# Three-pass float32r score matmuls for the last mLSTM head: query/key convolution outputs kept as high and low parts

A Trainium2 kernel in Tile, reviewed for correctness before it was run.

## The reference

~~~python
import jax, jax.numpy as jnp
from jax import lax
import numpy as np
D_MODEL = 1024
BATCH = 1
SEQ = 512
DEPTH = 1
D_MIX = 2 * D_MODEL
D_ML = D_MIX // 2
N_ML_HEADS = 4
ML_HEAD_DIM = D_ML // N_ML_HEADS
QK_CONV = 4
ML_CHUNK = 128
D_CV = D_MIX - D_ML
CV_KERNEL = 31
N_IN = 2 * D_ML + D_ML + D_ML + 2 * N_ML_HEADS + 2 * D_CV
D_FF = ((8 * D_MODEL // 3 + 127) // 128) * 128
FFN_KERNEL = 3
N_MOD = 6
EPS = 1e-6
kernel_name = "hymba_style_mlstm_conformer_convffn_block"
def rms_norm(x, g):
    xf = x.astype(jnp.float32)
    y = xf * lax.rsqrt(jnp.mean(xf * xf, axis=-1, keepdims=True) + EPS)
    return (y * g.astype(jnp.float32)).astype(x.dtype)
def layer_norm(x, g, b):
    xf = x.astype(jnp.float32)
    mu = jnp.mean(xf, axis=-1, keepdims=True)
    var = jnp.mean(jnp.square(xf - mu), axis=-1, keepdims=True)
    y = (xf - mu) * lax.rsqrt(var + EPS)
    return (y * g.astype(jnp.float32) + b.astype(jnp.float32)).astype(x.dtype)
def causal_dwconv(x, w, b):
    K, C = w.shape
    y = lax.conv_general_dilated(
        x, w[:, None, :].astype(x.dtype), window_strides=(1,), padding=[(K - 1, 0)],
        dimension_numbers=("NWC", "WIO", "NWC"), feature_group_count=C)
    return y + b
def mlstm_chunkwise(q, k, v, i_pre, f_pre):
    Bsz, S, H, Dh = q.shape
    L = ML_CHUNK
    nc = S // L
    def chunks(t):
        t = t.astype(jnp.float32).reshape((Bsz, nc, L, H) + t.shape[3:])
        return jnp.moveaxis(t, (1, 3), (0, 2))
    qc = chunks(q)
    kc = chunks(k) * (Dh ** -0.5)
    vc = chunks(v)
    ic = chunks(i_pre)
    lfc = jax.nn.log_sigmoid(chunks(f_pre))
    causal = jnp.tril(jnp.ones((L, L), dtype=bool))
    def step(carry, inp):
        C, n, m = carry
        q_, k_, v_, i_, lf_ = inp
        b = jnp.cumsum(lf_, axis=-1)
        dmat = jnp.where(causal, b[..., :, None] - b[..., None, :] + i_[..., None, :], -jnp.inf)
        m_t = jnp.maximum(b + m[..., None], jnp.max(dmat, axis=-1))
        w_inter = jnp.exp(b + m[..., None] - m_t)
        scores = jnp.einsum("bhtd,bhsd->bhts", q_, k_) * jnp.exp(dmat - m_t[..., None])
        num = (w_inter[..., None] * jnp.einsum("bhtd,bhde->bhte", q_, C)
               + jnp.einsum("bhts,bhse->bhte", scores, v_))
        den = w_inter * jnp.einsum("bhtd,bhd->bht", q_, n) + jnp.sum(scores, axis=-1)
        h = num / jnp.maximum(jnp.abs(den), jnp.exp(-m_t))[..., None]
        b_last = b[..., -1]
        g = b_last[..., None] - b + i_
        m_new = jnp.maximum(b_last + m, jnp.max(g, axis=-1))
        decay = jnp.exp(b_last + m - m_new)
        kw = k_ * jnp.exp(g - m_new[..., None])[..., None]
        C = decay[..., None, None] * C + jnp.einsum("bhsd,bhse->bhde", kw, v_)
        n = decay[..., None] * n + jnp.sum(kw, axis=2)
        return (C, n, m_new), h
    init = (jnp.zeros((Bsz, H, Dh, Dh), jnp.float32),
            jnp.zeros((Bsz, H, Dh), jnp.float32),
            jnp.zeros((Bsz, H), jnp.float32))
    _, h = lax.scan(step, init, (qc, kc, vc, ic, lfc))
    return jnp.moveaxis(h, (0, 2), (1, 3)).reshape(Bsz, S, H, Dh)
def setup_inputs(seed: int = 0) -> dict:
    key = jax.random.key(seed)
    ks = jax.random.split(key, 24)
    def nrm(k, shape, scale):
        return jax.random.normal(k, shape, jnp.float32) * scale
    def gain(k, shape):
        return 1.0 + nrm(k, shape, 0.05)
    Ly = DEPTH
    fbias = jnp.linspace(3.0, 6.0, N_ML_HEADS, dtype=jnp.float32)[None, :] + nrm(ks[9], (Ly, N_ML_HEADS), 0.1)
    return {
        "x": nrm(ks[0], (BATCH, SEQ, D_MODEL), 1.0),
        "c": nrm(ks[1], (BATCH, D_MODEL), 1.0),
        "ada_w": nrm(ks[2], (Ly, D_MODEL, N_MOD * D_MODEL), 0.5 * D_MODEL ** -0.5),
        "ada_b": nrm(ks[3], (Ly, N_MOD * D_MODEL), 0.02),
        "mix_pre_g": gain(ks[4], (Ly, D_MODEL)),
        "mix_post_g": gain(ks[5], (Ly, D_MODEL)),
        "w_in": nrm(ks[6], (Ly, D_MODEL, N_IN), D_MODEL ** -0.5),
        "qk_conv_w": nrm(ks[7], (Ly, QK_CONV, 2 * D_ML), QK_CONV ** -0.5),
        "qk_conv_b": nrm(ks[8], (Ly, 2 * D_ML), 0.02),
        "igate_b": nrm(ks[10], (Ly, N_ML_HEADS), 0.1),
        "fgate_b": fbias,
        "ml_norm_g": gain(ks[11], (Ly, D_ML)),
        "cv_dw_w": nrm(ks[12], (Ly, CV_KERNEL, D_CV), CV_KERNEL ** -0.5),
        "cv_dw_b": nrm(ks[13], (Ly, D_CV), 0.02),
        "cv_ln_g": gain(ks[14], (Ly, D_CV)),
        "cv_ln_b": nrm(ks[15], (Ly, D_CV), 0.02),
        "w_out": nrm(ks[16], (Ly, D_MIX, D_MODEL), D_MIX ** -0.5),
        "ffn_pre_g": gain(ks[17], (Ly, D_MODEL)),
        "ffn_post_g": gain(ks[18], (Ly, D_MODEL)),
        "ffn_up": nrm(ks[19], (Ly, D_MODEL, 2 * D_FF), D_MODEL ** -0.5),
        "ffn_conv_w": nrm(ks[20], (Ly, FFN_KERNEL, 2 * D_FF), FFN_KERNEL ** -0.5),
        "ffn_conv_b": nrm(ks[21], (Ly, 2 * D_FF), 0.02),
        "ffn_down": nrm(ks[22], (Ly, D_FF, D_MODEL), D_FF ** -0.5),
    }
def reference(x, c, ada_w, ada_b, mix_pre_g, mix_post_g, w_in, qk_conv_w, qk_conv_b,
              igate_b, fgate_b, ml_norm_g, cv_dw_w, cv_dw_b, cv_ln_g, cv_ln_b, w_out,
              ffn_pre_g, ffn_post_g, ffn_up, ffn_conv_w, ffn_conv_b, ffn_down):
    Bsz, S, _ = x.shape
    H, Dh = N_ML_HEADS, ML_HEAD_DIM
    cond = jax.nn.silu(c)
    for l in range(DEPTH):
        mod = cond @ ada_w[l] + ada_b[l]
        sh1, sc1, g1, sh2, sc2, g2 = jnp.split(mod[:, None, :], N_MOD, axis=-1)
        u = rms_norm(x, mix_pre_g[l]) * (1.0 + sc1) + sh1
        proj = u @ w_in[l]
        qk_raw, v, o_pre, gates, glu = jnp.split(
            proj, [2 * D_ML, 3 * D_ML, 4 * D_ML, 4 * D_ML + 2 * H], axis=-1)
        qk = jax.nn.silu(causal_dwconv(qk_raw, qk_conv_w[l], qk_conv_b[l]))
        q, k = jnp.split(qk, 2, axis=-1)
        heads = lambda t: t.reshape(Bsz, S, H, Dh)
        h = mlstm_chunkwise(heads(q), heads(k), heads(v),
                            gates[..., :H] + igate_b[l], gates[..., H:] + fgate_b[l])
        h = rms_norm(h, ml_norm_g[l].reshape(H, Dh)).reshape(Bsz, S, D_ML)
        h = (h * jax.nn.sigmoid(o_pre.astype(jnp.float32))).astype(x.dtype)
        a, gt = jnp.split(glu, 2, axis=-1)
        y = causal_dwconv(a * jax.nn.sigmoid(gt), cv_dw_w[l], cv_dw_b[l])
        y = jax.nn.silu(layer_norm(y, cv_ln_g[l], cv_ln_b[l]))
        mix = jnp.concatenate([h, y], axis=-1) @ w_out[l]
        x = x + g1 * rms_norm(mix, mix_post_g[l])
        u = rms_norm(x, ffn_pre_g[l]) * (1.0 + sc2) + sh2
        up = causal_dwconv(u @ ffn_up[l], ffn_conv_w[l], ffn_conv_b[l])
        a, gt = jnp.split(up, 2, axis=-1)
        f = (jax.nn.silu(gt) * a) @ ffn_down[l]
        x = x + g2 * rms_norm(f, ffn_post_g[l])
    return x
_drawn_inputs = setup_inputs
def setup_inputs(seed=0):
    import zlib
    import numpy as np
    out = dict(_drawn_inputs(seed))
    spreads = {}
    factors = {'mix_pre_g': 3.764,
     'mix_post_g': 3.507,
     'qk_conv_b': 64.0,
     'igate_b': 200.0,
     'ml_norm_g': 5.96,
     'cv_dw_b': 6.54,
     'cv_ln_g': 4.35,
     'cv_ln_b': 22.314,
     'ffn_pre_g': 3.004,
     'ffn_post_g': 3.99,
     'ffn_conv_b': 7.391}
    for name, (base, spread) in spreads.items():
        noise = np.random.default_rng([zlib.crc32(name.encode()), seed]).standard_normal(out[name].shape)
        drawn = base * np.exp(spread * noise) if base else spread * noise
        out[name] = __import__('jax').numpy.asarray(drawn.astype(out[name].dtype))
    for name, factor in factors.items():
        out[name] = (out[name] * factor).astype(out[name].dtype)
    return out
~~~

## The kernel before

This version passed the check below.

Parts that the change does not touch are left out, as marked.

~~~python
from contextlib import ExitStack, contextmanager
import numpy as np
import concourse.bass as bass
import concourse.tile as tile
from concourse import mybir
from concourse._compat import with_exitstack
from concourse.masks import make_identity
F32 = mybir.dt.float32
F32R = mybir.dt.float32r
BF16 = mybir.dt.bfloat16
AF = mybir.ActivationFunctionType
ALU = mybir.AluOpType
PSUM = bass.MemoryType.PSUM
P = 128
D = 1024
T = 512
KT = D // P
NT = T // P
H = 4
DH = 256
DFF = 2816
NF = DFF // P
CK = 31
LATER = 100000
EPS = 1e-6
SLOTS = 36
SIDES = 2
ADAS = 2
SIDE = 5
WARM = (8, 8, 8, 0, 6)
FROM_START = 5
CVS = 4
WSLOTS = 20
RAWS = 2
VEC = {}
# ... lines 36 to 43 left out
NVEC = _n
PLAIN = [*range(8, 16), 6, 7]
NP = len(PLAIN)
PAIRS = 3
@with_exitstack
def decoder_layer(ctx, tc, w_glu0, x, c, adaT, vecs, w_glu, w_qko, w_v0, w_vo, w_mq, w_out, w_up, w_down, out):
    nc = tc.nc
    V, S, G, PE = nc.vector, nc.scalar, nc.gpsimd, nc.tensor
    const = ctx.enter_context(tc.tile_pool(name="const", bufs=1))
    slots = ctx.enter_context(tc.tile_pool(name="slots", bufs=SLOTS))
    sides = ctx.enter_context(tc.tile_pool(name="sides", bufs=SIDES))
    wpool = ctx.enter_context(tc.tile_pool(name="wpool", bufs=WSLOTS))
    raws = ctx.enter_context(tc.tile_pool(name="raws", bufs=RAWS))
    upool = ctx.enter_context(tc.tile_pool(name="upool", bufs=1))
    dram = ctx.enter_context(tc.tile_pool(name="dram", bufs=1, space=bass.MemoryType.DRAM))
    adas = ctx.enter_context(tc.tile_pool(name="adas", bufs=ADAS))
    small = ctx.enter_context(tc.tile_pool(name="small", bufs=6))
    psum = ctx.enter_context(tc.tile_pool(name="psum", bufs=1, space=PSUM))
    early_pool = tc.tile_pool(name="early", bufs=2)
    early_raws = early_pool.__enter__()
    @contextmanager
    def in_order():
# ... lines 66 to 70 left out
        for ins in traced[a:]:
            if ins.engine in (V.engine, S.engine, G.engine):
                if ins.engine in last:
                    tc.add_manual_dep(ins, last[ins.engine].name, mybir.DependencyInfo(mybir.DependencyClass.NoSync, mybir.DependencyReason.DATA),
                                      reason="program order")
                last[ins.engine] = ins
    def slot(name, dt=F32):
        return slots.tile([P, T], dt, tag="t", name=name)
    def side(name):
        return sides.tile([P, 4 * T], F32, tag="sd", name=name)
# ... lines 81 to 83 left out
    def mmbank(name):
        return psum.tile([P, T], F32, tag="mm", bufs=4, name=name)
    def atbank(name):
        return psum.tile([P, T], F32, tag="at", bufs=2, name=name)
    cspool = tc.tile_pool(name="cspool", bufs=1, space=PSUM)
    cps = cspool.__enter__().tile([P, D], F32, name="cps")
    cvpool = []
    def cvbank(name):
        return cvpool[0].tile([P, T], F32, tag="cv", name=name)
    ident = const.tile([P, P], F32, name="ident")
    make_identity(nc, ident)
    ones = const.tile([P, P], F32, name="ones")
    V.memset(ones, 1.0)
    tri = const.tile([P, P], F32, name="tri")
    G.affine_select(out=tri, in_=ones, pattern=[[1, P]], compare_op=ALU.is_ge, fill=0.0, base=0, channel_multiplier=-1)
    cmask = const.tile([P, P], F32, name="cmask")
    V.memset(cmask, 0.0)
    G.affine_select(out=cmask, in_=cmask, pattern=[[1, P]], compare_op=ALU.is_ge, fill=1e30, base=0, channel_multiplier=-1)
    zero = const.tile([P, 1], F32, name="zero")
    V.memset(zero, 0.0)
    mhalf = const.tile([P, NT], F32, name="mhalf")
    V.memset(mhalf, -0.5)
    vec = const.tile([P, NVEC], F32, name="vec")
    cb = const.tile([P, D], F32, name="cb")
    crow = [slot(f"crow{hf}") for hf in range(2)]
    xjunks = [slot(f"xjunk{hf}") for hf in range(2)]
    for hf, eng in ((0, V), (1, G)):
        eng.memset(crow[hf], 0.0)
    for _ in range(FROM_START):
        PE.matmul(cps[:, :P], ones, ones, start=True, stop=True)
    for hf in range(2):
        nc.sync.dma_start(xjunks[hf][:1, :], c[hf * T : (hf + 1) * T].rearrange("(a n) -> a n", a=1))
    xn = [[slot(f"xn{tt}_{hf}") for hf in range(2)] for tt in range(NT)]
    def x_load(tts):
        for tt in tts:
# ... lines 119 to 121 left out
    FIRST = VEC["mix_pre_g"][1]
# ... lines 123 to 128 left out
    first_silu = const.tile([P, 1], F32, name="first_silu")
# ... lines 130 to 134 left out
    mod = const.tile([P, 48], F32, name="mod")
    spare = []
    cvw = const.tile([P, CK * KT], F32, name="cvw")
    ghalf = const.tile([P, KT], F32, name="ghalf")
    nhalf = const.tile([P, KT], F32, name="nhalf")
    ada_rows = {}
    def ada_load(i):
# ... lines 142 to 144 left out
        elif 30 <= i < 32:
            if i % 2 == 0:
                spare.append(side(f"ada_{i}"))
            r = spare[-1][:, (i % 2) * D : (i % 2 + 1) * D]
        elif i in (34, 35):
            r = (wide1 if i == 34 else wide2)[:, :D]
        else:
            r = adas.tile([P, D], F32, tag="ada", name=f"ada_{i}")
        ada_rows[i] = r
        return nc.scalar.dma_start(r, adaT[i])
    def ada_sum(i):
        junk = small.tile([P, D], BF16, tag="junk", bufs=1, name=f"junk_{i}")
# ... lines 157 to 164 left out
    def w_split(src, name, pool=None, tag="w", eng=None):
        n = src.shape[1]
        pool = pool or wpool
        hi = pool.tile([P, T], F32R, tag=tag, name=f"{name}h")
        lo = pool.tile([P, T], F32R, tag=tag, name=f"{name}l")
        last_hi[0] = S.activation(hi[:, :n], src, AF.Copy)
        last_w[0] = (eng or G).tensor_tensor(out=lo[:, :n], in0=src, in1=hi[:, :n].bitcast(F32), op=ALU.subtract)
        return hi, lo
    def w_load(view, name, pool=None, tag="w", eng=None):
        n = view.shape[1]
        r = raws.tile([P, 2048], F32, tag="raw", name=name)
        nc.sync.dma_start(r[:, :n], view)
        return [w_split(r[:, a : min(a + T, n)], f"{name}_{a}", pool, tag, eng) for a in range(0, n, T)]
    def blk(pieces, b):
        hi, lo = pieces[b // 4]
        a = (b % 4) * P
        return hi[:, a : a + P], lo[:, a : a + P]
    def mm3(ps, a, b, start, stop, again=False):
        for i, (l, r) in enumerate(((a[0], b[0]), (a[0], b[1]), (a[1], b[0]))):
            PE.matmul(ps, l, r, start=start and i == 0, stop=stop and i == 2, skip_group_check=again)
# ... lines 185 to 194 left out
    def rms_part(ps, n, scale, name):
        m = n // P
        t = small.tile([P, NT], F32, tag="rt", name=f"{name}_t")
        V.tensor_scalar(out=t[:, :m], in0=ps[:, :m], scalar1=scale, scalar2=EPS, op0=ALU.mult, op1=ALU.add)
        r = small.tile([P, NT], F32, tag="rr", name=f"{name}_r")
        G.tensor_tensor(out=r[:, :m], in0=t[:, :m], in1=mhalf[:, :m], op=ALU.pow)
        return r
    RD = float(D) ** 0.5
    first = []
    def first_load(k):
        r = (raws if k % 4 < 2 else early_raws).tile([P, 2048], F32, tag="raw", name=f"ada{k}")
        for i in range(2):
            for a in range(0, D, T if k == 0 and i else D):
                n = T if k == 0 and i else D
                nc.sync.dma_start(r[:, i * D + a : i * D + a + n], adaT[2 * k + i, :, a : a + n])
        first.append(r)
    first_load(0)
    nc.sync.dma_start(vec[:, :FIRST], vecs[:, :FIRST])
# ... lines 213 to 226 left out
    ccol = const.tile([P, NT], F32, name="ccol")
# ... lines 228 to 234 left out
    for tt in range(NT):
        xsq = small.tile([P, 2], F32, tag="adap", name=f"xsq{tt}")
        V.scalar_tensor_tensor(out=xjunks[1], in0=xn[tt][1], scalar=1.0, in1=xn[tt][1], op0=ALU.mult, op1=ALU.mult, accum_out=xsq[:, 1:])
        S.activation(xjunks[0], xn[tt][0], AF.Square, accum_out=xsq[:, :1])
        xs = small.tile([P, 2], F32, tag="gsk", name=f"xs{tt}")
# ... lines 240 to 246 left out
        G.tensor_tensor(out=xs[:, 1:], in0=xs[:, :1], in1=mhalf[:, :1], op=ALU.pow)
        xss.append(xs)
        if tt == 1:
            V.tensor_copy(ccol, xT_ps[4][:, 3 * P : 3 * P + NT])
    for d in range(NT):
        PE.matmul(shift0, first[0][:, D + d * P : D + (d + 1) * P], ccol[:, d : d + 1], start=d == 0, stop=d == NT - 1)
    bp1 = const.tile([P, KT], F32, name="bp1")
    G.tensor_scalar(out=bp1, in0=vcols("ada_b", 0, 2 * KT).rearrange("p (j two) -> p j two", two=2)[:, :, 0], scalar1=1.0, scalar2=None,
                    op0=ALU.add)
    g32 = const.tile([P, KT], F32, name="g32")
    G.tensor_scalar(out=g32, in0=vcols("mix_pre_g", 0, KT), scalar1=RD, scalar2=None, op0=ALU.mult)
    parts = {}
    def part_first():
        part, gsk = parts[0] = small.tile([P, 2], F32, tag="adap", name="adap0"), small.tile([P, 2], F32, tag="gsk", name="gsk0")
        for i, a in ((0, 0), (1, T)):
            junk = small.tile([P, D], BF16, tag="junk", bufs=1, name=f"junk0_{i}")
# ... lines 263 to 268 left out
    for _ in range(WARM[4]):
        turn_x(5, NT - 1)
    xr = [slot(f"xr{j}") for j in range(KT)]
    def x_out(j, eng):
        if eng is S:
            S.activation(xr[j], xT_ps[j], AF.Copy)
        else:
            V.tensor_copy(xr[j], xT_ps[j])
    def u_tiles(name):
        hi = upool.tile([P, KT, T], F32R, tag="uh", name=f"{name}h")
        lo = upool.tile([P, KT, T], F32R, tag="ul", name=f"{name}l")
        return hi, lo, [(hi[:, j, :], lo[:, j, :]) for j in range(KT)]
    _, _, u = u_tiles("u")
    def make_u(j, src, n, gs, sh, rb, hi, lo, name):
        t = slots.tile([P, T], F32, tag="t", name=f"{name}t")[:, :n]
# ... lines 284 to 292 left out
    def part_sum(k, i):
        if i == 0:
            parts[k] = small.tile([P, 2], F32, tag="adap", name=f"adap{k}"), small.tile([P, 2], F32, tag="gsk", name=f"gsk{k}")
        part = parts[k][0]
        junk = small.tile([P, D], BF16, tag="junk", bufs=1, name=f"junk{k}_{i}")
# ... lines 298 to 305 left out
    def w_rows(k):
        if k not in (2, 3):
            rows0[k] = adas.tile([P, D], F32, tag="ada", name=f"wglu0_{k}")
# ... lines 309 to 311 left out
    def w_part(k, a, n):
        wk.append(w_split(rows0[k][:, a : a + n], f"wglu0_{k}_{a}"))
    def glu_pass(ps, i, p):
        a, b = ((0, 0), (1, 0), (0, 1))[p]
        PE.matmul(ps, blk(wk, i)[a], u[k][b], start=k == 0 and p == 0, stop=k == KT - 1 and p == 1)
    for k in range(KT):
# ... lines 318 to 378 left out
        if k == 6:
            V.tensor_scalar(out=cvw, in0=vcols("cv_dw_w", 0, CK * KT), scalar1=0.5, scalar2=None, op0=ALU.mult)
            V.tensor_scalar(out=ghalf, in0=vcols("ml_norm_g", 0, KT), scalar1=0.5, scalar2=None, op0=ALU.mult)
            V.tensor_scalar(out=nhalf, in0=vcols("ml_norm_g", 0, KT), scalar1=-0.5, scalar2=None, op0=ALU.mult)
    S.activation(cb, cps, AF.Copy)
    opening.__exit__(None, None, None)
    for i, ps in enumerate(banks0):
# ... lines 386 to 388 left out
    vpool = ctx.enter_context(tc.tile_pool(name="vpool", bufs=2))
    cvs = ctx.enter_context(tc.tile_pool(name="cvs", bufs=CVS))
    cvpool.append(ctx.enter_context(tc.tile_pool(name="cvpool", bufs=2, space=PSUM)))
    cvx = [None] * KT
    gts = []
    mixq = {q: dram.tile([P, PAIRS * T], F32, tag=f"mixq{q}", name=f"mixq{q}") for q in range(1, 5)}
# ... lines 395 to 397 left out
    def mix_add(q, src):
        tc.cur_priority += LATER
        tc.add_manual_dep(G.dma_start(mixq[q], src, accum_op=ALU.add, max_dma_last_dim=2048).ins, last_w[0].ins.name,
# ... lines 401 to 409 left out
    def proj(ps, pieces, off):
        for k in range(KT):
            mm3(ps, blk(pieces, off + k), u[k], k == 0, k == KT - 1)
    for i in range(G0 // 2):
        glu_gate(i)
# ... lines 415 to 428 left out
    gz = const.tile([P, NT, 2 * H], F32, name="gz")
    GB = 2 * H
    def v_tile(h):
        dt = F32R if h == H - 1 else F32
        va = vpool.tile([P, 2 * T + 8], dt, tag="vh", name=f"v{h}").rearrange("p (c n) -> p c n", c=NT)
        V.tensor_copy(va[:, :, DH:], ones[:, None, :2].to_broadcast([P, NT, 2]))
        vs[h] = [va[:, cc, :] for cc in range(NT)]
        if h == H - 1:
            va = vpool.tile([P, 2 * T + 8], dt, tag="vh", name=f"vl{h}").rearrange("p (c n) -> p c n", c=NT)
            V.tensor_copy(va[:, :, DH:], zero[:, None, :].to_broadcast([P, NT, 2]))
            vl.extend(va[:, cc, :] for cc in range(NT))
    last_gz = [None]
    def make_v0():
        n = DH + GB
        wv = []
        for q in range(0, KT, 4):
            r = raws.tile([P, 2048], F32, tag="raw", name=f"wv0_{q}")
# ... lines 446 to 449 left out
        for tt, ps in enumerate(banks):
            ts = slice(tt * P, (tt + 1) * P)
            for k in range(KT):
                mm3(ps[:, :n], (u[k][0][:, ts], u[k][1][:, ts]), wv[k], k == 0, k == KT - 1)
            last_gz[0] = V.tensor_tensor(out=gz[:, tt, :], in0=ps[:, DH : DH + GB], in1=vcols("gate_b", 0, GB), op=ALU.add)
            S.activation(vs[0][tt][:, :DH], ps[:, :DH], AF.Copy)
    def part_of(two, tt):
        return two[tt // 2][:, (tt % 2) * DH : (tt % 2 + 1) * DH]
    def make_vo(h):
        w = []
        for q in range(2):
            r = raws.tile([P, 2048], F32, tag="raw", name=f"wvo{h}_{q}")
            nc.sync.dma_start(r, w_vo[h - 1, q])
            for a in range(0, 4 * T, T):
                w.append(w_split(r[:, a : a + T], f"wvo{h}_{q}_{a}"))
                if h > 1 and q == 1 and a == 0:
                    behind(last_hi[0], q_read[1])
        v_tile(h)
        gate = [slot(f"so{h}_{i}") for i in range(2)]
        heads[h][3].extend(gate)
        def some(tt, ps, ks):
            ts = slice(tt * P, (tt + 1) * P)
            for k in ks:
                mm3(ps, (u[k][0][:, ts], u[k][1][:, ts]), w[k], k == 0, k == KT - 1, True)
        def values_out(tt, ps):
            S.activation(vs[h][tt][:, :DH], ps[:, :DH], AF.Copy)
            if h == H - 1:
                V.tensor_tensor(out=vl[tt][:, :DH], in0=ps[:, :DH], in1=vs[h][tt][:, :DH].bitcast(F32), op=ALU.subtract)
            S.activation(part_of(gate, tt), ps[:, DH:], AF.Tanh, scale=0.5)
        for tt in range(NT if h < H - 1 else 2):
            ps = mmbank(f"vo{h}_{tt}")
            some(tt, ps, range(KT))
            values_out(tt, ps)
            yield
        if h == H - 1:
            both = [mmbank(f"vo{h}_{tt}") for tt in (2, 3)]
            for k in range(KT):
                for tt, ps in zip((2, 3), both):
                    some(tt, ps, [k])
                if k == KT // 2 - 1:
                    yield
            for tt, ps in zip((2, 3), both):
                values_out(tt, ps)
            yield
    def conv4(ps, i, name):
        t = slot(f"{name}c")
        w = lambda tap: vcol("qk_conv_w", tap * 16 + i)
        last_read[0] = S.activation(t, ps, AF.Identity, bias=vcol("qk_conv_b", i), scale=w(3))
        for d in range(1, 4):
            last_e[0] = V.scalar_tensor_tensor(out=t[:, d:], in0=ps[:, : T - d], scalar=w(3 - d), in1=t[:, d:], op0=ALU.mult, op1=ALU.add)
        last_silu[0] = S.activation(t, t, AF.Silu)
        return t
    last_silu = [None]
    q_silu, q_read, last_read = [None, None], [None, None], [None]
    hy = [None] * (2 * KT)
    heads = {}
    def head_load(h):
        pieces = []
        for part in range(2 if h else 3):
            pieces += w_load(w_qko[(2 * h + 1 if h else 0) + part], f"wqko{h}_{part}")
        heads[h] = (pieces, [], [], [])
    def head_proj(h, i):
        pieces, qs, ks, so = heads[h]
        ps = mmbank(f"qko{h}_{i}")
        proj(ps, pieces, i * KT)
        e = 2 * h + i % 2
        if i < 2:
            qs.append(conv4(ps, e, f"q{h}_{i}"))
            q_silu[i], q_read[i] = last_silu[0], last_read[0]
        elif i < 4:
            ks.append(conv4(ps, 8 + e, f"k{h}_{i}"))
        else:
            t = slot(f"so{h}_{i}")
            S.activation(t, ps, AF.Tanh, scale=0.5)
            so.append(t)
    last_lo = [None]
    last_e = [None]
    last_fac = [None]
    HT = T // 2
    left = [{} for _ in range(PAIRS)]
    def minus(out, a, b, eng=G):
        return eng.tensor_tensor(out=out, in0=a, in1=b, op=ALU.subtract)
    last_left = [None]
    def left_parts(h, t0, t1):
        z = left[h]
        c0, c1 = 2 * h, 2 * h + 1
        g0, g1, n0 = ghalf[:, c0 : c0 + 1], ghalf[:, c1 : c1 + 1], nhalf[:, c0 : c0 + 1]
        yx = slot(f"myx{h}")
        a11 = slot(f"ma{h}", F32R)
        S.activation(a11[:, :HT], t0[:, :HT], AF.Copy, scale=g0)
        S.activation(yx[:, HT:], t0[:, HT:], AF.Copy, scale=g0)
        S.activation(yx[:, :HT], t1[:, HT:], AF.Copy, scale=g1)
        hi, lo = slot(f"mh{h}", F32R), slot(f"ml{h}", F32R)
        S.activation(hi, t1, AF.Copy, scale=g1)
        z["14"], z["23"] = a, b = slot(f"ms14_{h}"), slot(f"ms23_{h}")
        mac = lambda out, t, g, other, op: V.scalar_tensor_tensor(out=out, in0=t, scalar=g, in1=other, op0=ALU.mult, op1=op)
        mac(a11[:, HT:], t0[:, :HT], g0, a11[:, :HT].bitcast(F32), ALU.subtract)
        mac(b[:, HT:], t0[:, :HT], g0, yx[:, HT:], ALU.subtract)
        mac(a[:, :HT], t0[:, HT:], g0, yx[:, :HT], ALU.subtract)
        last_lo[0] = mac(lo, t1, g1, hi.bitcast(F32), ALU.subtract)
        mac(b[:, :HT], t0[:, :HT], n0, a[:, :HT], ALU.add)
        last_left[0] = mac(a[:, HT:], t1[:, :HT], g1, b[:, :HT], ALU.add)
        z["11"] = a11[:, :HT], a11[:, HT:], 0
        z["12"], z["22"] = (hi, lo, 0), (hi, lo, HT)
        tc.cur_priority += LATER
        sums_split(h, "23", (slot(f"ms23h{h}", F32R), slot(f"ms23l{h}", F32R)))
        tc.cur_priority -= LATER
    def sums_split(p, which, home):
        src = left[p].pop(which)
        hi, lo = home
        S.activation(hi, src, AF.Copy)
        minus(lo, src, hi.bitcast(F32))
        for n, q in enumerate(which):
            left[p][f"s{q}"] = hi, lo, n * HT
    @contextmanager
    def urgent():
        tc.cur_priority -= LATER
        yield
        tc.cur_priority += LATER
    def attention(h, hbank=None):
        _, qs, ks, so = heads[h]
        if h == H - 1:
            eh = head_tiles("Eh", F32R)
            el.extend(head_tiles("El", F32R))
        for cc in range(NT):
            n = NS[cc]
            sp = atbank(f"s{h}_{cc}")
            for d in range(2):
                PE.matmul(sp[:, :n], ks[d][:, cc * P : (cc + 1) * P], qs[d][:, cc * P :], start=d == 0, stop=d == 1)
            last_e[0] = V.scalar_tensor_tensor(out=E[h][cc], in0=sp[:, :n], scalar=DH**-0.5, in1=E[h][cc], op0=ALU.mult, op1=ALU.mult)
            if h == H - 1:
                hi = eh[cc]
                S.activation(hi, E[h][cc], AF.Copy)
                (V if cc < 2 else G).tensor_tensor(out=el[cc], in0=E[h][cc], in1=hi.bitcast(F32), op=ALU.subtract)
            if cc in ((0, 2, 3) if h == 0 else (1, 3)):
                yield
        ssq = small.tile([P, NT], F32, tag="ssq", name=f"ssq{h}")
        dm = small.tile([P, NT], F32, tag="dm", name=f"dm{h}")
        hn = [slot(f"hn{h}_{i}") for i in range(2)]
        for tt in range(NT):
            o = atbank(f"o{h}_{tt}")
            for cc in range(tt + 1):
                a = (tt - cc) * P
                if h == H - 1:
                    mm3(o[:, : DH + 2], (eh[cc][:, a : a + P], el[cc][:, a : a + P]), (vs[h][cc], vl[cc]), cc == 0, cc == tt)
                    continue
                PE.matmul(o[:, : DH + 2], E[h][cc][:, a : a + P], vs[h][cc], start=cc == 0, stop=cc == tt)
            junk = small.tile([P, DH], BF16, tag="junk2", bufs=1, name=f"junko{h}_{tt}")
            hv = hn[tt // 2][:, (tt % 2) * DH : (tt % 2 + 1) * DH]
            S.activation(dm[:, tt : tt + 1], o[:, DH : DH + 1], AF.Abs)
            copied = S.activation(hv, o[:, :DH], AF.Copy)
            if tt == 1 and 0 < h < H - 1:
                behind(q_silu[1], copied)
            S.activation(junk, hv, AF.Square, accum_out=ssq[:, tt : tt + 1])
            if h and tt % 2:
                V.scalar_tensor_tensor(out=hn[tt // 2], in0=so[tt // 2], scalar=1.0, in1=hn[tt // 2], op0=ALU.add, op1=ALU.mult)
            if tt in (1, 2):
                yield
        rd = small.tile([P, NT], F32, tag="rd", name=f"rd{h}")
        fac = small.tile([P, NT], F32, tag="fac", name=f"fac{h}")
        V.tensor_tensor(out=dm, in0=dm, in1=em[:, :, h], op=ALU.max)
# ... lines 611 to 617 left out
        for tt in range(NT):
            hv = hn[tt // 2][:, (tt % 2) * DH : (tt % 2 + 1) * DH]
            if h == H - 1:
                S.activation(hv, hv, AF.Copy, scale=fac[:, tt : tt + 1])
                continue
            V.tensor_scalar(out=hv, in0=hv, scalar1=fac[:, tt : tt + 1], scalar2=rd[:, tt : tt + 1], op0=ALU.mult, op1=ALU.mult)
        yield
        turned_h = []
        for e in range(2):
# ... lines 627 to 630 left out
            if not h:
                V.scalar_tensor_tensor(out=tp, in0=so[e], scalar=1.0, in1=tp, op0=ALU.add, op1=ALU.mult)
            turned_h.append(tp)
            if h < PAIRS:
                if e:
                    left_parts(h, *turned_h)
                continue
            t, g = tp, ghalf[:, 2 * h + e : 2 * h + e + 1]
            hi, lo = slot(f"hh{h}_{e}", F32R), slot(f"hl{h}_{e}", F32R)
            S.activation(hi, t, AF.Copy, scale=g)
            last_lo[0] = V.scalar_tensor_tensor(out=lo, in0=t, scalar=g, in1=hi.bitcast(F32), op0=ALU.mult, op1=ALU.subtract)
            hy[2 * h + e] = (hi, lo)
    make_v0()
    mix_add(4, mixq[2])
    def g16(name):
        return const.tile([P, NT, H], F32, name=name)
# ... lines 647 to 657 left out
    OFF = [0, 512, 896, 1152]
    NS = [T - cc * P for cc in range(NT)]
    PLACE = [(0, 0), (1, 0), (2, 0), (1, 384)]
    def head_tiles(name, dt, three=None):
        three = three or [slots.tile([P, T], dt, tag="t", name=f"{name}{i}") for i in range(3)]
        return [three[s][:, a : a + n] for (s, a), n in zip(PLACE, NS)]
    E = [None] * H
    last_exp = [None]
    LO = 32
    Mhl = const.tile([P, T], F32R, name="Mhl")
    G.memset(Mhl.bitcast(F32), 0.0)
    pick = const.tile([P, H], F32R, name="pick")
# ... lines 670 to 672 left out
    def make_E(h):
        mb = atbank(f"Mb{h}")
        PE.matmul(mb, pick[:, h : h + 1].to_broadcast([P, P]), Mhl, start=True, stop=True)
        md = slot(f"Md{h}")
        V.tensor_tensor(out=md.rearrange("p (t m) -> p t m", t=NT), in0=mb.rearrange("p (t m) -> p t m", t=NT),
                        in1=cmask[:, None, :].to_broadcast([P, NT, P]), op=ALU.add)
        E[h] = head_tiles(f"E{h}", F32)
        for cc in range(NT):
            b = ga[:, cc, h : h + 1]
            S.activation(E[h][cc][:, :P], md[:, cc * P : (cc + 1) * P], AF.Exp, bias=b, scale=-1.0)
            if cc < NT - 1:
                last_exp[0] = S.activation(E[h][cc][:, P:], mb[:, (cc + 1) * P :], AF.Exp, bias=b, scale=-1.0)
    head_load(0)
    head_proj(0, 0)
# ... lines 687 to 693 left out
    V.tensor_tensor(out=ga, in0=gz[:, :, :H], in1=fv, op=ALU.subtract)
    S.activation(Fc, fv, AF.Copy)
    head_proj(0, 3)
    aps = atbank("aT")
    for tt in range(NT):
        PE.transpose(aps[:H, tt * P : (tt + 1) * P], ga[:, tt, :], ident)
    Mr = slot("Mr")[:H, :]
    V.tensor_tensor_scan(out=Mr, data0=aps[:H, :], data1=zero[:H, :].to_broadcast([H, T]), initial=0.0, op0=ALU.max, op1=ALU.max)
    S.activation(Mhl[:H, :], Mr, AF.Copy)
    V.tensor_tensor(out=Mhl[LO : LO + H, :], in0=Mr, in1=Mhl[:H, :].bitcast(F32), op=ALU.subtract)
    head_proj(0, 4)
# ... lines 705 to 713 left out
    RD = float(D) ** 0.5
    gains = const.tile([P, 4 * KT], F32, name="gains")
    rows_d = [dram.tile([D], F32, tag=f"row{i}", name=f"row_d{i}") for i in range(4)]
    last_sent = [None]
    def send_rows(a, n, queue=nc.scalar):
        ps = atbank(f"gT{a}")
        PE.transpose(ps[:n, :P], gains[:, a : a + n], ident)
        t = side(f"gTs{a}") if a == 3 * KT else slot(f"gTs{a}") if a == 0 else vpool.tile([P, 2 * T + 8], F32, tag="vh", name=f"gTs{a}")
# ... lines 722 to 733 left out
    x1_d = [[dram.tile([P, T], F32, tag=f"x1d{tt}_{hf}", name=f"x1d{tt}_{hf}") for hf in range(2)] for tt in range(NT)]
    def cvtile(name):
        return cvs.tile([P, T], F32, tag="cvs", name=name)
    def sq_sum(src, col, name):
        junk = small.tile([P, T], BF16, tag="junks", bufs=1, name=f"{name}junk")
        S.activation(junk, src, AF.Square, accum_out=col)
    last_factor = [None]
    def token_factor(sq, name):
        t = small.tile([P, 1], F32, tag="tt", name=f"{name}t")
        last_factor[0] = V.tensor_scalar(out=t, in0=sq[:, :1], scalar1=sq[:, 1:2], scalar2=D * EPS, op0=ALU.add, op1=ALU.add)
        r = small.tile([P, 1], F32, tag="tr", name=f"{name}r")
# ... lines 745 to 749 left out
    msq = const.tile([P, 2 * NT], F32, name="msq")
    mixa = [mmbank(f"mixa{tt}") for tt in range(NT)]
    def mix_plain(n, banks, w, tts, start=False):
        k = PLAIN[n]
        for tt in tts:
            mm3(banks[tt], (hy[k][0][:, tok(tt)], hy[k][1][:, tok(tt)]), w, start, n == NP - 1, True)
    def wo_load(n, m):
        r = raws.tile([P, 2048], F32, tag="raw", name=f"wo0_{n}")
# ... lines 758 to 770 left out
    def right_load(view, name, make=lambda name: raws.tile([P, 2048], F32, tag="raw", name=name)):
# ... lines 772 to 774 left out
    def right_split(loaded, pool=None, tag="w"):
        r, name = loaded
        return [w_split(r[:, p * T : (p + 1) * T], f"{name}_{p}", pool, tag) for p in range(PAIRS)]
    def mix_product(which, w, banks, p, start=False):
        hi, lo, off = left[p][which]
        for q, ps in enumerate(banks):
            ts = slice(off + q * P, off + (q + 1) * P)
            mm3(ps, (hi[:, ts], lo[:, ts]), w[p], start and p == 0, p == PAIRS - 1, True)
    last_kept = [None, None]
    def kept(banks, name):
        out = [cvtile(f"{name}{q}") for q in range(2)]
        last_kept[0] = S.activation(out[0], banks[0], AF.Copy)
        last_kept[1] = V.tensor_copy(out[1], banks[1])
        return out
    ys = [None] * KT
    ysum = const.tile([P, T], F32, name="ysum")
    ysq = const.tile([P, T], F32, name="ysq")
    def behind(ins, anchor):
        tc.add_manual_dep(ins.ins, anchor.ins.name, mybir.DependencyInfo(mybir.DependencyClass.NoSync, mybir.DependencyReason.DATA),
                          reason="order on an engine")
    def conv_tile(j, every=CK):
# ... lines 796 to 799 left out
        def side_tap(d, anchor=None):
            t = cvs.tile([P, T], F32, tag="cvs", name=f"cs{j}_{d}")
            if d == 1:
                V.memset(t[:, :d], 0.0)
            tap = S.activation(t[:, d:], cvx[j][:, : T - d], AF.Copy, scale=w(CK - 1 - d))
            if anchor is not None:
                behind(tap, anchor)
            if side:
                G.tensor_tensor(out=side[0][:, d:], in0=side[0][:, d:], in1=t[:, d:], op=ALU.add)
            else:
                side.append(t)
        early = SIDE if every == CK else 2
        for d in range(1, early + 1):
# ... lines 813 to 822 left out
        y = cvx[j]
        S.activation(y, cp, AF.Copy)
        G.tensor_tensor(out=y, in0=y, in1=side[0], op=ALU.add)
        ys[j] = y
# ... lines 827 to 837 left out
    FREE = 5
# ... lines 839 to 864 left out
    def norm_sums():
        yr.append(colsum(ysq, T, "ry_s", cvbank))
    def norm_factor():
        yr.append(rms_part(yr[0], T, 1.0 / D, "ry"))
    def norm_rows():
        yr.append(bcast(yr[1], T, "ry_b", cvbank))
    def norm_scale(a, b):
        for j in range(a, b):
# ... lines 873 to 876 left out
    def norm_round(a, b):
        for j in range(a, b):
            hi, lo = hy[KT + j] = slot(f"yh{j}", F32R), slot(f"yl{j}", F32R)
            S.activation(hi, ys[j], AF.Copy)
    def norm_rest(a, b):
        for j in range(a, b):
# ... lines 883 to 956 left out
    spare.append(upool.tile([P, KT, T], F32, tag="ul", name="spare"))
# ... lines 958 to 967 left out
    s14 = upool.tile([P, KT, T], F32R, tag="uh", name="ms14")
# ... lines 969 to 1016 left out
    wide1, wide2 = (vpool.tile([P, 2 * T + 8], F32, tag="vh", name=f"wide{n}") for n in (1, 2))
# ... lines 1018 to 1044 left out
    banks = [atbank(f"mixb{tt}") if tt < 2 else cvbank(f"mixb{tt}") for tt in range(NT)]
    mg = [slot(f"mg{tt}") for tt in range(NT)]
    x1 = side_parts("x1_0") + side_parts("x1_1")
    x1 = [x1[2 * tt : 2 * tt + 2] for tt in range(NT)]
    EARLY = 2
    def wo1_load(a, b):
        r = raws.tile([P, 2048], F32, tag="raw", name=f"wo1_{a}")
# ... lines 1052 to 1099 left out
    u2h = upool.tile([P, 2, KT, HT], F32R, tag="uh", name="u2h")
    u2l = upool.tile([P, 2, KT, HT], F32R, tag="ul", name="u2l")
    uns = {}
    def chain_sums(tt):
        ps = banks[tt]
        sq_sum(ps, msq[:, 2 * tt + 1 : 2 * tt + 2], f"mixb{tt}")
        un = adas.tile([P, D], F32, tag="ada", name=f"un{tt}")
# ... lines 1107 to 1110 left out
    def chain_x(tt, r, between=lambda: None):
        xsq = small.tile([P, 2], F32, tag="xsq", name=f"xsq{tt}")
# ... lines 1113 to 1117 left out
    def chain_u(tt, r):
        for hf, un in enumerate(uns[tt]):
            if hf:
                V.tensor_scalar(out=un, in0=x1[tt][hf], scalar1=r, scalar2=None, op0=ALU.mult)
            else:
                S.activation(un, x1[tt][hf], AF.Copy, scale=r)
    turned = {}
    def turn_tile(tt, bank=atbank):
# ... lines 1126 to 1144 left out
    def turn_hi(tt, hf):
        z, hi, _ = turn_views(tt, hf)
        S.activation(hi, z, AF.Copy)
    def turn_lo(tt, hf):
        z, hi, lo = turn_views(tt, hf)
# ... lines 1150 to 1153 left out
    def raw_up(i):
        r = raws.tile([P, 2048], F32, tag="raw", name=f"wup{i}")
# ... lines 1156 to 1158 left out
    def up_split(i, r, pool, tag):
        q = len(up_w[i])
        up_w[i].append(w_split(r[:, q * T : (q + 1) * T], f"wup{i}_{q * T}", pool, tag, V))
    NE = 2
    early = []
    def halves(z):
        return z.rearrange("p (h t) -> p h t", h=2)
    def x1_store(tt):
        for hf in range(2):
            nc.sync.dma_start(x1_d[tt][hf], x1[tt][hf])
    def up_half(th, i, only=None, ks=range(KT)):
        for half, ps in enumerate(early[i]):
            if only not in (None, half):
                continue
            for k in ks:
                mm3(ps[:, th * HT : (th + 1) * HT], blk(up_w[i], half * KT + k), (u2h[:, th, k, :], u2l[:, th, k, :]), k == 0, k == KT - 1)
    up_w = {0: w_load(w_up[0], "wup0", slots, "t", V)}
    x1_in(range(1))
    raw1 = raw_up(1)
    x1_in(range(1, NT))
    LAST = NP - EARLY
# ... lines 1180 to 1258 left out
    JP = NF // 2
    GJ = 4
    AT = [3, 4, 6, 7, 9, 10, 12, 13, 15, 16, 18]
    spill = {q: dram.tile([P, JP * T], F32, tag=f"spill{q}", name=f"spill{q}") for q in ("s34", "a22")}
    spill_t = dram.tile([P, JP * 4 * T], F32, tag="spillt", name="spill_t")
# ... lines 1264 to 1277 left out
    def split_f(src, name, wide, home=None):
        if home is not None:
            hi, lo = home
        elif wide:
            hl = vpool.tile([P, 2 * T + 8], F32R, tag="vh", name=name)
            hi, lo = hl[:, :T], hl[:, T : 2 * T]
        else:
            hi, lo = slot(f"{name}h", F32R), slot(f"{name}l", F32R)
        S.activation(hi, src, AF.Copy)
        V.tensor_tensor(out=lo, in0=src, in1=hi.bitcast(F32), op=ALU.subtract)
        return hi, lo
    for i in range(NF):
        if i < NE:
            pa, pg = early[i]
        else:
# ... lines 1293 to 1304 left out
            for half in range(2):
                ps = mmbank(f"up{i}_{half}")
                for k in range(KT):
                    mm3(halves(ps), blk(pieces, half * KT + k), (u2h[:, :, k, :], u2l[:, :, k, :]), k == 0, k == KT - 1)
                both.append(ps)
            pa, pg = both
        a = conv3(pa, i, f"fa{i}")
        g = conv3(pg, NF + i, f"fg{i}")
        anchor[0] = S.activation(g, g, AF.Silu)
        if i % 2 == 0:
            x_, r_, *more = side_parts(f"f{i}") if i >= AT[-1] else [slot(f"f{q}{i}") for q in "xr"]
        cs = slice(i % 2 * HT, (i % 2 + 1) * HT)
        V.tensor_tensor(out=x_[:, cs], in0=a[:, :HT], in1=g[:, :HT], op=ALU.mult)
        V.tensor_tensor(out=r_[:, cs], in0=a[:, HT:], in1=g[:, HT:], op=ALU.mult)
        if i % 2:
            y_, q_ = more or [slot(f"f{q}{i}") for q in "yq"]
            G.tensor_tensor(out=y_[:, :HT], in0=r_[:, :HT], in1=r_[:, HT:], op=ALU.add)
            G.tensor_tensor(out=y_[:, HT:], in0=y_[:, :HT], in1=x_[:, :HT], op=ALU.subtract)
# ... lines 1323 to 1325 left out
            if i == NF - 1:
                ends = [adas.tile([P, D], F32R, tag="ada", name=f"f{q}{i}") for q in "xy"]
                home = [(z[:, :T], z[:, T:]) for z in ends]
            af.append(split_f(x_, f"fx{i}", i == 1, home[0]))
            asum.append(split_f(y_, f"fy{i}", i == 1, home[1]))
            j = i // 2
            nc.scalar.dma_start(spill["s34"][:, j * T : (j + 1) * T], q_)
# ... lines 1333 to 1337 left out
    fsq = const.tile([P, 2 * NT], F32, name="fsq")
# ... lines 1339 to 1342 left out
    ring = [upool.tile([P, KT, T], F32, tag=tag, name=f"ring{tag}").rearrange("p j t -> p (j t)") for tag in ("uh", "ul")]
    rings = [z[:, a : a + 2048] for a in (0, 2048) for z in ring]
    def product(weights, left, th, hf, name, js=range(JP), start=False, by_tile=JP):
        late = []
        for a in range(js.start, js.stop, GJ):
            m = min(GJ, js.stop - a)
            turn_at = at[0] % (RAWS + len(rings))
            r = raws.tile([P, 2048], F32, tag="raw", name=f"{name}_{a}") if turn_at < RAWS else rings[turn_at - RAWS]
            at[0] += 1
            nc.sync.dma_start(r[:, : m * T].rearrange("p (j n) -> p j n", j=m), weights(a, a + m))
            for n in range(m):
# ... lines 1354 to 1359 left out
                else:
                    late.append((j, w))
        return late
    def piece(left, q, w, ps, start, stop):
        hi, lo, off = left
        ts = slice(off + q * P, off + (q + 1) * P)
        mm3(ps, (hi[:, ts], lo[:, ts]), w, start, stop, True)
    def plain(q):
        return lambda a, b: w_down[a:b, :, q * T : (q + 1) * T].rearrange("j p n -> p j n")
    def summed(q):
        return lambda a, b: spill_t[:, a * 4 * T : b * 4 * T].rearrange("p (j q n) -> p j q n", j=b - a, q=4)[:, :, q, :]
    def keep(th, hf, name, make=cvtile):
        out = [make(f"{name}{q}") for q in range(2)]
        for q, t in enumerate(out):
            S.activation(t, banks[2 * th + q][hf], AF.Copy)
        return out
    def put(kept, th, hf):
# ... lines 1377 to 1379 left out
    def back(q, a, b, size):
# ... lines 1381 to 1383 left out
        for n in range(0, (b - a) * size, T):
            m = min(T, (b - a) * size - n)
            hi, lo = slot(f"{q}_{a}_{n}h", F32R), slot(f"{q}_{a}_{n}l", F32R)
            S.activation(hi[:, :m], t[:, n : n + m], AF.Copy)
            G.tensor_tensor(out=lo[:, :m], in0=t[:, n : n + m], in1=hi[:, :m].bitcast(F32), op=ALU.subtract)
            out.append((hi, lo))
        return out
    product(plain(0), lambda j: (*af[j], 0), 1, 1, "p1", start=True)
# ... lines 1392 to 1400 left out
    product(summed(1), lambda j: (*s34[j], 0), 1, 1, "p7")
    u3 = keep(1, 1, "ku3", slot)
    put(p5, 1, 1)
    t4 = summed(2)
# ... lines 1405 to 1415 left out
    def scaled(tt, hf):
        res[tt, hf] = slot(f"fo{tt}_{hf}")
        return V.tensor_tensor(out=res[tt, hf], in0=banks[tt][hf], in1=g2r[hf], op=ALU.mult)
    def finish(tt, r):
# ... lines 1420 to 1423 left out
    def a22_left(j):
        return *a22[j // 2], j % 2 * HT
    g2r = row(3, lambda n: [slot(f"{n}r{hf}") for hf in range(2)], "g2", nc.sync)
    for tt in range(0, NT, 2):
        xr[tt, 0], xr[tt, 1], xr[tt + 1, 0], xr[tt + 1, 1] = side_parts(f"xr{tt}")
# ... lines 1429 to 1441 left out
    for tt in range(2, NT):
        for j, w in late:
            piece(a22_left(j), tt - 2, w, banks[tt][0], False, j == JP - 1)
        square(tt, 0)
        r = token_factor(fsq[:, 2 * tt : 2 * tt + 2], f"ro{tt}")
        behind(scaled(tt, 0), last_factor[0])
        finish(tt, r)
def _layout(i):
# ... lines 1450 to 1464 left out
    vecs = {
        "ada_b": vec(f("ada_b")[0])[:, ada_order],
        "gate_b": np.broadcast_to(np.tile(gate_b, NT), (P, NT * 2 * H)),
# ... lines 1468 to 1489 left out
def kernel(**inputs):
    import concourse.bacc as bacc
    from concourse.bass_utils import run_bass_kernel_spmd
    nc = bacc.Bacc("TRN2", target_bir_lowering=False, num_devices=1, dynamic_dma_scratch_size=1024)
    arrays, args = {}, []
    for name, a in _layout(inputs).items():
        arrays[f"in_{name}"] = a
        args.append(nc.dram_tensor(f"in_{name}", a.shape, mybir.dt.from_np(a.dtype), kind="ExternalInput").ap())
    out = nc.dram_tensor("out", (T, D), F32, kind="ExternalOutput").ap()
# ... lines 1499 to 1505 left out
~~~

## The change

For the last head, the query and key tiles leave the four-tap convolution as a rounded float32r high part plus a float32r remainder, instead of one float32 tile. The score products then run through `mm3` as three float32r matmuls, which is meant to cost less TensorE time than float32 matmuls while keeping nearly the same accuracy. The remainder overwrites the convolution tile in place, so each query or key tile needs only one extra slot. A `SPLIT` tuple selects the heads that use this path.

~~~diff
--- before.py
+++ after.py
@@ -490,16 +490,23 @@
                     yield
             for tt, ps in zip((2, 3), both):
                 values_out(tt, ps)
             yield
-    def conv4(ps, i, name):
-        t = slot(f"{name}c")
+    def conv4(ps, i, name, split=False):
+        whole = slot(f"{name}c", F32R) if split else slot(f"{name}c")
+        t = whole.bitcast(F32) if split else whole
         w = lambda tap: vcol("qk_conv_w", tap * 16 + i)
         last_read[0] = S.activation(t, ps, AF.Identity, bias=vcol("qk_conv_b", i), scale=w(3))
         for d in range(1, 4):
             last_e[0] = V.scalar_tensor_tensor(out=t[:, d:], in0=ps[:, : T - d], scalar=w(3 - d), in1=t[:, d:], op0=ALU.mult, op1=ALU.add)
         last_silu[0] = S.activation(t, t, AF.Silu)
+        if split:
+            hi = slot(f"{name}h", F32R)
+            S.activation(hi, t, AF.Copy)
+            minus(whole, t, hi.bitcast(F32))
+            return hi, whole
         return t
+    SPLIT = (H - 1,)
     last_silu = [None]
     q_silu, q_read, last_read = [None, None], [None, None], [None]
     hy = [None] * (2 * KT)
     heads = {}
@@ -513,12 +520,12 @@
         ps = mmbank(f"qko{h}_{i}")
         proj(ps, pieces, i * KT)
         e = 2 * h + i % 2
         if i < 2:
-            qs.append(conv4(ps, e, f"q{h}_{i}"))
+            qs.append(conv4(ps, e, f"q{h}_{i}", h in SPLIT))
             q_silu[i], q_read[i] = last_silu[0], last_read[0]
         elif i < 4:
-            ks.append(conv4(ps, 8 + e, f"k{h}_{i}"))
+            ks.append(conv4(ps, 8 + e, f"k{h}_{i}", h in SPLIT))
         else:
             t = slot(f"so{h}_{i}")
             S.activation(t, ps, AF.Tanh, scale=0.5)
             so.append(t)
@@ -574,8 +581,11 @@
         for cc in range(NT):
             n = NS[cc]
             sp = atbank(f"s{h}_{cc}")
             for d in range(2):
+                if h in SPLIT:
+                    mm3(sp[:, :n], [z[:, cc * P : (cc + 1) * P] for z in ks[d]], [z[:, cc * P :] for z in qs[d]], d == 0, d == 1)
+                    continue
                 PE.matmul(sp[:, :n], ks[d][:, cc * P : (cc + 1) * P], qs[d][:, cc * P :], start=d == 0, stop=d == 1)
             last_e[0] = V.scalar_tensor_tensor(out=E[h][cc], in0=sp[:, :n], scalar=DH**-0.5, in1=E[h][cc], op0=ALU.mult, op1=ALU.mult)
             if h == H - 1:
                 hi = eh[cc]
~~~

## The check

The check is the build for the chip, then a run in the instruction-level simulator with its race detector on. The run must end, and the outputs must be finite and agree with the reference within bounds. The ways it can end:

A. it passes
B. a data race: two accesses to the same memory (SBUF, PSUM or DRAM) that nothing orders, a PSUM bank conflict among them
C. a semaphore race: a wait that different increments can meet, or an increment or clear that is not ordered with a wait and can change what the wait sees
D. deadlock or hang: instructions wait on each other for ever, whether the build finds the cycle, the simulator stops, or the run times out
E. NaN or inf turns up in an output or on the way
F. wrong values: finite, but they differ from the reference by more than the check allows
G. a read of memory that was never written or still holds another tile's data, or an access out of bounds
H. the build refuses the kernel: no space, an operand or instruction that the hardware rules do not allow, or a check of the builder such as low-precision accumulation
I. the chip stops the program with an error

## The review, before the run

**Slot order against the manual edge (least trusted).** For head 3, `conv4` now takes a second tile of tag "t": `hi = slot(f"{name}h", F32R)`. Its first write is `S.activation(hi, t, AF.Copy)`, which reads the Silu result. Before the change, the only slot tile in `conv4` was first written by the `AF.Identity` activation, which needs only the PSUM bank.

The Silu is not free to run when its data is ready. `head_proj` stores it with `q_silu[i], q_read[i] = last_silu[0], last_read[0]`. `attention(h)` for h = 1 and 2 then does `behind(q_silu[1], copied)` at `tt == 1`. The first argument of `behind` waits for the second.

In `attention(2)` the stored Silu must belong to head 3. Were it head 2's own, that Silu would wait for an attention output that needs it, and the earlier version could not have passed. So `head_proj(3, 1)` is traced before that line.

It is also traced before the whole segment that holds `tt = 0` and `tt = 1`. For h = 2 the generator yields after cc = 3 and next after `tt == 1`, and no yield lies between those two trips. In code order, `q3_1h` is therefore written before `hn2_0`.

Tile makes first writes of one tag in code order, and both tiles are tag "t". The chain is:
1. The first write of `hn2_0` (`copied`, tt = 0) waits its turn behind the first write of `q3_1h`.
2. That write reads the Silu output of `q3_1`.
3. That Silu waits, by `behind`, for `copied` at tt = 1.
4. `copied` at tt = 1 writes the second half of `hn2_0` (`hn[tt // 2]` is `hn[0]` for both trips), so it needs the slot from step 1.

This is a cycle, and free slots do not open it. With the old `conv4` it did not exist, because `q3_1c` got its slot at the Identity activation and the Silu wrote into a slot already held. Head 2's query is not in `SPLIT`, so the edge made in `attention(1)` stays harmless.

**Slot count.** Four more tiles (two queries, two keys) live until head 3's scores are done, out of `SLOTS = 36`. Head 3 also needs three slots each for E, Eh and El, two gates, and the kept left parts of earlier pairs. The schedule in the omitted lines prevents an exact count. This is a second, weaker road to the same failure.

**In-place remainder.** `minus(whole, t, hi.bitcast(F32))` reads and writes the same elements on GpSimd at equal offsets. `hi` is copied from `t` first; the write after that read and the read of `hi` are tracked dependences. Existing code already updates tiles in place on GpSimd and uses bitcast views of tiles.

**Operand types.** The final writers of both parts output F32R. Earlier F32 writes through a bitcast of the same tile could trouble a producer check. `G.memset(Mhl.bitcast(F32), 0.0)` feeds an F32R matmul in the version that passed, but that is a memset, not an activation or scalar_tensor_tensor as here, so it does not settle this.

**PSUM group.** `mm3(..., d == 0, d == 1)` starts on the first of six matmuls and stops on the last. The output is at most 512 columns, one bank of `atbank`. The scalar_tensor_tensor that follows reads it under Tile's ordering.

**Shapes and indices.** `ks[d]` and `qs[d]` are pairs. Each part is sliced by the same columns as before, with keys stationary and queries moving. `minus` and `SPLIT` are defined before the first call.

**Numerics.** hi·hi + hi·lo + lo·hi drops only lo·lo, as every other `mm3` in the kernel does.

**Uninitialised reads.** Identity fills the whole tile, and `hi` is written in full before use.

**Memory.** No pool grows, so no new space failure is visible.

Chances: A 17%, B 2%, C 1%, D 70%, E 1%, F 2%, G 1%, H 5%, I 1%.
Forecast: D

## The result

The version deadlocked.

~~~text
DeadlockException: Deadlock detected!
Tile spare_3179 (needed by I-3188, InstDMACopy from kernel.py::154) is waiting for a slot of tag 'ul' of pool 'upool' (bufs=1); all of that tag's slots are held by ul_282.
Tile ada_30_3577 (needed by I-3578, InstDMACopy from kernel.py::154) is waiting for a slot of tag 'sd' of pool 'sides' (bufs=2); all of that tag's slots are held by gt0_648, gt4_797.
Tile ms14_3192 (needed by I-3586, InstActivation from kernel.py::567) is waiting for a slot of tag 'uh' of pool 'upool' (bufs=1); all of that tag's slots are held by uh_281.
Tile vl3_2978 (needed by I-2979, InstTensorCopy from kernel.py::438) is waiting for a slot of tag 'vh' of pool 'vpool' (bufs=2); all of that tag's slots are held by v2_2514, v3_2976.
Tile mt2_3225 (needed by I-3226, InstDMACopy from kernel.py::783) is waiting for a slot of tag 'raw' of pool 'raws' (bufs=2); all of that tag's slots are held by m11_3197, m21_3211.
Tile o2_2_2932 (needed by I-2933, InstMatmult from kernel.py::606) is waiting for a slot of tag 'at' of pool 'psum' (bufs=2); all of that tag's slots are held by o2_0_2878, o2_1_2884.
Tile m11_2h_3207 (needed by I-3209, InstActivation from kernel.py::170) is waiting for a slot of tag 'w' of pool 'wpool' (bufs=20); all of that tag's slots are held by m11_0h_3199, m11_0l_3200, m11_1h_3203, m11_1l_3204, wvo3_0_0h_2942, wvo3_0_0l_2943, wvo3_0_1024h_2950, wvo3_0_1024l_2951, wvo3_0_1536h_2954, wvo3_0_1536l_2955, wvo3_0_512h_2946, wvo3_0_512l_2947, wvo3_1_0h_2960, wvo3_1_0l_2961, wvo3_1_1024h_2968, wvo3_1_1024l_2969, wvo3_1_1536h_2972, wvo3_1_1536l_2973, wvo3_1_512h_2964, wvo3_1_512l_2965.
If the tiles on a line above must be live at the same time, raise bufs= for their tag or give some of them another tag.
  line 1509, in kernel: with tile.TileContext(nc, schedule_with_timeline_sim=True) as tc:
~~~

## Why

**The cause.** For head 3, `conv4` now takes a second tile of tag "t" after the Silu:

`hi = slot(f"{name}h", F32R)`
`S.activation(hi, t, AF.Copy)`

The first write of that tile reads the Silu result. The Silu of the second query tile also carries a scheduling edge, made in `attention` for h = 1 and 2:

`if tt == 1 and 0 < h < H - 1:`
`behind(q_silu[1], copied)`

`behind(ins, anchor)` makes `ins` wait for `anchor`, so the Silu waits for `copied` of `tt == 1`. In `attention(2)` that Silu is head 3's. Head 2's own Silu feeds head 2's scores, so an edge on it would already have closed a cycle in the version that passed.

**Code order.** `head_proj(3, 1)` is traced before the edge is made. The numbers show that nothing else is traced between trips 0 and 1 of the `tt` loop. `o2_0` is 2878. One matmul, the junk tile, Abs, Copy and Square take 2879 to 2883, and `o2_1` is 2884. So `q3_1h` stands before both copies in code order. By the same count the copies are 2882 for tt = 0 and 2889 for tt = 1.

**The cycle.**
1. The Copy of tt = 0 is the first write of `hn2_0`, also tag "t". First writes of one tag keep code order, so it waits for the first write of `q3_1h`.
2. That write needs the Silu.
3. The Silu waits for the Copy of tt = 1.
4. That Copy writes the other half of `hn2_0`, since `hn[tt // 2]` is `hn[0]` in both trips. It cannot run until `hn2_0` has its slot.

**The message.** With both copies held, `o2_0` and `o2_1` keep the two "at" banks. `o2_2`, which is later in code, waits for one of them at I-2933. That is the earliest waiter printed. `v2` is read by the o2 matmuls of tt = 2 and 3, so it keeps a "vh" slot. `v3`, traced after it, holds the other, and `vl3`, later still, waits. The remaining lines name later tiles.

No line names tag "t". A tile whose turn had come and which found no slot free should have been listed like the others. Its absence fits a queue held by order rather than by the count of 36.

**Before the change.** `q3_1c` took its slot at the `AF.Identity` activation, which has no such edge. The Silu then wrote into a slot already held, so the same edge closed no cycle. Head 2 is not in `SPLIT`, so the edge made in `attention(1)` stays harmless.

**Lines with no part in it.** The `mm3` call on the scores, the bitcast and the in-place `minus` do not enter the cycle. Key tiles also gain a second tile, but no printed line puts an edge on a key Silu.

**Repair.** No repair is shown. The smallest one is to skip the edge where the next head is split, by adding `and h + 1 not in SPLIT` to the condition (not run). The edge is NoSync and joins instructions on unrelated tiles, so no data depends on it. Removing it there breaks step 3, which cures this cycle rather than hiding it. The cost may be a worse order on ScalarE. Giving the high part its own tag would break step 1 instead, if space allows (not run).

**Not settled.** The message names neither `q3_1h` nor `hn2_0`; both are inferred from the code and from the missing tag. It does not say why the `wvo3` weights are still held. Nor does it show whether four more "t" tiles fit the schedule once the cycle is gone.

## On a chip

No program reaches a chip: the exception is raised in the build, at the `tile.TileContext` line, because no schedule satisfies the slot order and the manual edge together. This rests on the tool message and the code.

## The review in hindsight

The review was right, and for the reason the evidence supports. The deciding step was to ask when the new tile gets its slot: "That write reads the Silu output of `q3_1`", where the old tile had its slot at the Identity activation. From there it followed `behind(q_silu[1], copied)` and saw that both trips write `hn[0]`.

It used the fact that the earlier version passed to show whose Silu the edge binds. It used the yields to place `q3_1h` before `hn2_0`. The tile numbers bear out that no other code is traced between the two trips.

The "second, weaker road" through the count of 36 slots found no support, since the message has no line for tag "t". It was ranked below the cycle, so it did no harm.

## What to carry to other kernels

When a change adds a tile to a shared tag, find its first write and everything that write waits for, manual scheduling edges included. First writes of a tag go in code order, so a late first write holds back every later tile of that tag even while slots are free. If a manual edge makes that first write wait for an instruction that needs a later tile of the same tag, the build deadlocks. When reading the message, note which tags are missing as well as which are full.
